# A change to a kernel

A Trainium2 kernel in raw Bass. Each change is traced through the code before it is run; then its result is given, and at the end why.

## The inputs

From the reference program:

~~~python
D_MODEL = 1024
BATCH = 1
SEQ = 512
DEPTH = 1
N_HEADS = 8
HEAD_DIM = 64
V_DIM = 2 * HEAD_DIM
QK_WIDTH = N_HEADS * 2 * HEAD_DIM
ATTN_WIDTH = N_HEADS * V_DIM
Q_BLOCK = 128
SSM_WIDTH = D_MODEL // 2
SSM_GROUP = 16
SSM_GROUPS = SSM_WIDTH // SSM_GROUP
SSM_STATE = 64
DT_MIN = 1e-3
DT_MAX = 1e-1
D_FF = 4 * D_MODEL
N_BUCKETS = 32
MAX_DISTANCE = 128
EPS = 1e-6
IN_WIDTH = 2 * QK_WIDTH + ATTN_WIDTH + SSM_WIDTH + 2 * D_MODEL
SPLITS = [QK_WIDTH, 2 * QK_WIDTH, 2 * QK_WIDTH + ATTN_WIDTH,
          2 * QK_WIDTH + ATTN_WIDTH + SSM_WIDTH,
          2 * QK_WIDTH + ATTN_WIDTH + SSM_WIDTH + D_MODEL]
kernel_name = 'hybrid_diffattn_s5_gated_block'
~~~

The reference program's inputs, by name, type and shape:

~~~text
x: float32 [1, 512, 1024]
g_mix: float32 [1, 1024]
w_in: float32 [1, 1024, 5632]
lambda_q1: float32 [1, 64]
lambda_k1: float32 [1, 64]
lambda_q2: float32 [1, 64]
lambda_k2: float32 [1, 64]
subln_g: float32 [1, 128]
rel_bias: float32 [32, 8]
ssm_a_re: float32 [1, 32, 64]
ssm_a_im: float32 [1, 32, 64]
ssm_log_dt: float32 [1, 32]
ssm_b_re: float32 [1, 32, 64, 16]
ssm_b_im: float32 [1, 32, 64, 16]
ssm_c_re: float32 [1, 32, 16, 64]
ssm_c_im: float32 [1, 32, 16, 64]
ssm_d: float32 [1, 512]
w_glu: float32 [1, 512, 2048]
w_out: float32 [1, 1024, 1024]
g_mlp: float32 [1, 1024]
w1: float32 [1, 1024, 4096]
w2: float32 [1, 4096, 1024]
g_final: float32 [1024]
~~~

## The kernel

This version passes the check below. Parts that the changes do not touch are left out, as marked.

~~~python
import math
from contextlib import ExitStack
import numpy as np
import concourse.bass as bass
from concourse import mybir
from concourse.alu_op_type import AluOpType as ALU
ACT = mybir.ActivationFunctionType
F32 = mybir.dt.float32
F32R = mybir.dt.float32r
P = 128
SEQ, D_MODEL = 512, 1024
N_HEADS, HEAD_DIM, V_DIM = 8, 64, 128
SSM_WIDTH, SSM_GROUP, SSM_GROUPS, SSM_STATE = 512, 16, 32, 64
D_FF = 4096
N_BUCKETS, MAX_DISTANCE = 32, 128
EPS = 1e-6
LAM_INIT = 0.8 - 0.6 * math.exp(-0.3 * 0)
MASKED = -1e30
TOK = SEQ // P
KT = D_MODEL // P
UT = SSM_WIDTH // P
PAIRS = SSM_GROUPS // 2
CHUNK = 8
CHUNKS = SEQ // CHUNK
TAPS = 2 * CHUNK - 1
BIAS_W = 640
SKEW = 32
BLOCKS = N_HEADS * TOK
RING = 4
U_SSM, U_V, U_GA, U_QK, U_GS, U_GLU, U_OUT, U_MLP = 0, 4, 12, 20, 36, 44, 52, 60
U_BT, U_TAPS, U_DRIVE = 10, 13, 15
# ... lines 32 to 40 left out
B_SCORE, B_WT, B_O, B_QK, B_Y, B_S, B_T = 0, 2, 3, 4, 7, 4, 4
# ... lines 42 to 49 left out
def build(nc, x, g_mix, w_in, lambda_q1, lambda_k1, lambda_q2, lambda_k2, subln_g, rel_bias,
# ... lines 51 to 54 left out
    at = {"next": base}
    def sb(name, shape, dt=F32, offset=None):
        size = 4 * int(np.prod(shape[1:]))
        if offset is None:
            offset = at["next"]
            at["next"] += (size + 31) // 32 * 32
        at[name] = offset
        return nc.alloc_sbuf_tensor_at(name, list(shape), dt, offset=offset)
    def sem(name):
        return ctx.enter_context(nc.semaphore(name))
    ident = sb("ident", [P, P])
    hT_hi = sb("hT_hi", [P, KT, SEQ], F32R)
    hT_lo = sb("hT_lo", [P, KT, SEQ], F32R)
    raw = sb("raw", [P, RING, 1024])
    w_hi = sb("w_hi", [P, RING, 1024], F32R)
    w_lo = sb("w_lo", [P, RING, 1024], F32R)
    mixA = sb("mixA", [P, TOK, D_MODEL])
    V = sb("V", [P, TOK, D_MODEL])
    u_sb = sb("u_sb", [P, TOK, SSM_WIDTH])
    u_nat = sb("u_nat", [P, CHUNK, PAIRS, SSM_GROUP])
    BT = sb("BT", [P, PAIRS, 2, P])
    UTc = sb("UTc", [P, PAIRS, P])
    CL = sb("CL", [P, 2, PAIRS, CHUNK + 1, SSM_GROUP])
    S = sb("S", [P, 2, PAIRS, CHUNKS])
    qT = sb("qT", [P, 2, SEQ])
    kT = sb("kT", [P, 2, SEQ])
    bias = sb("bias", [P, 2, SEQ])
# ... lines 82 to 93 left out
    ms = sb("ms", [P, 3, 2, TOK])
    rstd = sb("rstd", [P, 3, TOK])
# ... lines 96 to 103 left out
    eps_t = sb("eps_t", [P, 1])
# ... lines 105 to 111 left out
    oneh = sb("oneh", [N_BUCKETS, BIAS_W], offset=pt + 18432)
    frow = sb("frow", [N_HEADS, BIAS_W], offset=pt + 20992)
# ... lines 114 to 118 left out
    lamv = sb("lamv", [P, 2, 2, HEAD_DIM], offset=at["BT"])
    rb = sb("rb", [N_BUCKETS, N_HEADS], offset=at["BT"] + 1024)
    dtt = sb("dtt", [PAIRS, 2, 2], offset=at["BT"] + 1088)
    BL = sb("BL", [P, PAIRS, 2, CHUNK, SSM_GROUP], offset=at["mixA"])
# ... lines 123 to 125 left out
    bl_t = sb("bl_t", [P, 2, PAIRS, CHUNK, SSM_GROUP], offset=at["CL"])
# ... lines 127 to 130 left out
    y_rows = sb("y_rows", [P, TOK, PAIRS, 2, SSM_GROUP], offset=at["u_sb"])
    em = sb("em", [P, 2, PAIRS, CHUNKS // 2], offset=pt + 16384)
    rt = sb("rt", [P, 4, PAIRS * CHUNKS], offset=at["CL"])
# ... lines 134 to 139 stand in the diff
    gT_hi = sb("gT_hi", [P, UT, SEQ], F32R, offset=at["qT"])
    gT_lo = sb("gT_lo", [P, UT, SEQ], F32R, offset=at["bias"])
    zt = sb("zt", [P, 2, SEQ], offset=at["Pm"] + 4096)
    x2 = sb("x2", [P, TOK, D_MODEL], offset=at["BT"])
    raw2 = sb("raw2", [P, RING, 1024], offset=at["u_sb"])
    T1_w = sb("T1_w", [P, 2, 1024], offset=at["UTc"])
    xg = sb("xg", [P, TOK, 512], offset=at["UTc"])
    fa_hi = sb("fa_hi", [P, 7, TILES, 256], F32R, offset=at["mixA"])
    fa_lo = sb("fa_lo", [P, 7, TILES, 256], F32R, offset=at["S"])
    fr = sb("fr", [P, 2, SEQ], offset=at["mixA"] + 28672)
    diag = sb("diag", [P, TOK, P], offset=at["mixA"] + 28672)
    ones = sb("ones", [P, P], offset=at["mixA"] + 28672 + 2048)
    fs = sb("fs", [P, 2, 2, SEQ], offset=at["CL"])
    gfin = sb("gfin", [P, D_MODEL], offset=at["CL"] + 8192)
    fsum = sb("fsum", [P, 4, 256], offset=at["CL"] + 12288)
    whole = sb("whole", [P, 2, SEQ], offset=at["CL"] + 12288)
    junk = sb("junk", [P, 512], offset=at["wT"])
    rows_rstd = sb("rows_rstd", [P, SEQ], offset=at["wT"] + 2048)
    ps = ctx.enter_context(nc.psum_tensor("ps", [P, 8, 512], F32))
    g1_col, g2_col, d_col = cols[:, 0:KT], cols[:, KT:2 * KT], cols[:, 2 * KT:2 * KT + UT]
# ... lines 160 to 165 stand in the diff
    raw2_in = [sem(f"raw2_in{i}") for i in range(RING)]
    diag_set = sem("diag_set"); rstd_spread = sem("rstd_spread"); rows_rstd_set = sem("rows_rstd_set")
    f_sum = sem("f_sum"); w_sum = sem("w_sum"); plus_done = sem("plus_done"); whole_set = sem("whole_set"); p1_joined = sem("p1_joined"); p6_joined = sem("p6_joined")
    c12_joined = sem("c12_joined"); p7_joined = sem("p7_joined"); c22_joined = sem("c22_joined"); c21_joined = sem("c21_joined")
    consts_in = sem("consts_in"); prm_in = sem("prm_in"); gfin_in = sem("gfin_in")
    frow_out = sem("frow_out"); frow_done = sem("frow_done"); frow_mm = sem("frow_mm")
    bias_in = [sem(f"bias_in{i}") for i in range(2)]
    raw_in = [sem(f"raw_in{i}") for i in range(RING)]
# ... lines 174 to 180 stand in the diff
    gates_done = sem("gates_done"); zt_used = sem("zt_used")
    cols_turned = sem("cols_turned"); cols_copied = sem("cols_copied")
    prep = sem("prep"); lam_dots = sem("lam_dots"); args_ready = sem("args_ready")
    prm_ready = sem("prm_ready"); prm_copied = sem("prm_copied"); prep_act = sem("prep_act")
    prm_turned = sem("prm_turned")
    bb_done = sem("bb_done"); bb_spread = sem("bb_spread"); spread_set = sem("spread_set"); c_turned = sem("c_turned"); c_packed = sem("c_packed")
    u_stored = sem("u_stored"); u_loaded = sem("u_loaded"); u_paired = sem("u_paired"); ut_turned = sem("ut_turned"); ut_copied = sem("ut_copied")
    BL_done = sem("BL_done"); bt_turned = sem("bt_turned"); bt_copied = sem("bt_copied"); CL_done = sem("CL_done")
    taps_mm = sem("taps_mm"); taps_set = sem("taps_set"); taps_stored = sem("taps_stored"); toep_in = sem("toep_in")
    drive_mm = sem("drive_mm"); drive_read = sem("drive_read"); states_done = sem("states_done")
    CL_kept = sem("CL_kept"); CL_crossed = sem("CL_crossed"); S_turned = sem("S_turned")
    y_mm = sem("y_mm"); y_copied = sem("y_copied"); y_stored = sem("y_stored"); y_loaded = sem("y_loaded"); y_ordered = sem("y_ordered")
    y_turned = sem("y_turned"); gelu_done = sem("gelu_done")
    gT_hi_done = sem("gT_hi_done"); gT_lo_done = sem("gT_lo_done")
    qk_copied = sem("qk_copied")
    score_ready = sem("score_ready"); score_read = sem("score_read"); nmax_ready = sem("nmax_ready")
    exp_done = sem("exp_done"); att_step = sem("att_step"); wT_ready = sem("wT_ready")
    wT_copied = sem("wT_copied"); pv_done = sem("pv_done"); o_squared = sem("o_squared")
# ... lines 199 to 272 left out
    def qk_bank(v):
        return B_SCORE if v == 1 else B_QK
# ... lines 275 to 286 left out
    def wait_rows(eng, c, t):
        if t < TOK - 1:
            eng.wait_ge(nat_ready, (TOK - 1) * c + t + 1)
        else:
# ... lines 291 to 297 stand in the diff
                sp.wait_ge(w_lo_done, u - RING + 1)
            dst = raw[:, u % RING, :]
            src = unit_source(u)
            sp.dma_start(dst.rearrange("p (k n) -> p k n", k=src.shape[1]), src).then_inc(raw_in[u % RING], 16)
        def load_bias(h):
            if h >= 2:
                sp.wait_ge(score_read, 2 * TOK * (h - 1))
            else:
                sp.wait_ge(taps_mm, 1)
                sp.wait_ge(frow_done, 16)
# ... lines 308 to 314 stand in the diff
                         (ssm_a_im[0].rearrange("(i two) s -> i (two s)", two=2), prm[:, 1, :])):
            sp.dma_start(dst, src).then_inc(prm_in, 16)
        for src, dst in ((bass.AP(subln_g.tensor, 0, [[0, P], [1, V_DIM]]), gsub[:, :]),
                         (bass.AP(lambda_q1.tensor, 0, [[0, P], [1, HEAD_DIM]]), lamv[:, 0, 0, :]),
# ... lines 319 to 325 stand in the diff
                         (ssm_c_re[0].rearrange("(t g) h s -> (g h) t s", g=8), c_nat[:, 0, :, 1, :]),
# ... lines 327 to 332 stand in the diff
                src = bass.AP(u_dram.tensor, 256 * g2, [[CHUNK * SSM_WIDTH, CHUNKS], [SSM_WIDTH, CHUNK], [1, 256]])
                dst = u_nat[64 * g2:64 * g2 + 64, :, :, :].rearrange("p t i h -> p t (i h)")
                sp.dma_start(dst, src).then_inc(u_loaded, 16)
        def store_taps():
            sp.wait_ge(taps_set, 2 * UT)
            sp.dma_start(taps_dram.rearrange("(b p) n -> p b n", p=P), taps[:, :, :]).then_inc(taps_stored, 16)
        def load_toep():
            sp.wait_ge(drive_mm, 2)
            sp.wait_ge(taps_stored, 16)
            row = TAPS * SSM_GROUP
            for t in range(CHUNK):
                src = bass.AP(taps_dram.tensor, SSM_GROUP * (CHUNK - 1 - t),
                              [[row, SSM_GROUP], [SSM_GROUP * row, SSM_GROUPS], [1, P]])
                sp.dma_start(toep[SSM_GROUP * t:SSM_GROUP * t + SSM_GROUP, :, :], src).then_inc(toep_in, 16)
        def cross_cl():
            sp.wait_ge(CL_done, 2)
            sp.dma_start(CLx[64:128, 0, :, :], CL[0:64, 1, :, 1:CHUNK + 1, :].rearrange("p i t h -> p i (t h)")).then_inc(CL_crossed, 16)
            sp.dma_start(CLx[0:64, 1, :, :], CL[64:128, 0, :, 1:CHUNK + 1, :].rearrange("p i t h -> p i (t h)")).then_inc(CL_crossed, 16)
        def turn_states():
            sp.wait_ge(states_done, 2)
            for g2 in range(2):
                for ri in range(2):
                    sp.dma_start(Sx[64 * ri:64 * ri + 64, g2, :, :], S[64 * g2:64 * g2 + 64, ri, :, :]).then_inc(S_turned, 16)
        def move_y():
            sp.wait_ge(y_copied, UT)
            for g2 in range(2):
                dst = bass.AP(y_dram.tensor, 256 * g2, [[CHUNK * SSM_WIDTH, CHUNKS], [SSM_WIDTH, CHUNK], [1, 256]])
                src = y_sb[64 * g2:64 * g2 + 64, :, :, :].rearrange("p t i h -> p t (i h)")
# ... lines 361 to 371 stand in the diff
                store_taps()
            if u == U_QK:
                load_bias(0)
                load_bias(1)
            if u == U_QK + 1:
                load_toep()
            if u == U_QK + 2:
# ... lines 379 to 385 stand in the diff
            if u == U_OUT:
                sp.wait_ge(y_mm, UT)
                for t in range(TOK):
                    sp.dma_start(x2[:, t, :], x[0, P * t:P * t + P, :]).then_inc(x_again, 16)
                sp.dma_start(gfin[:, :], bass.AP(g_final.tensor, 0, [[0, P], [1, D_MODEL]])).then_inc(gfin_in, 16)
        def load_block(m, src):
            landed = raw_in[m] if m < RING else raw2_in[m - RING]
            sp.dma_start(raw_slot(m).rearrange("p (k n) -> p k n", k=src.shape[1]), src).then_inc(landed, 16)
        for c in range(CHUNKS_FF):
            for n in range(UPS):
                if c == 0 and n < RING:
                    sp.wait_ge(w_lo_done, U_MLP + n - RING + 1)
                elif c == 0:
                    sp.wait_ge(y_turned, UT)
                else:
                    sp.wait_ge(w_sum, 4 * c)
                    sp.wait_ge(w_lo_done, product_unit(c - 1, (2, 4, 5, 6)[n // 2], n % 2) + 1)
                load_block(n, up_source(c, n))
            for m in range(UPS):
                sp.wait_ge(w_lo_done, up_unit(c, m) + 1)
                load_block(m, down_source(c, m))
        for t in range(TOK):
            sp.wait_ge(out_ready, t + 1)
# ... lines 409 to 415 stand in the diff
        h = last_half(t) if which else 1 - last_half(t)
        return slice(512 * h, 512 * h + 512)
    def gain_rows(eng, mult, t, done):
# ... lines 419 to 421 left out
    def _(pool):
        nc.gpsimd.memset(ident[:, :], 0.0).then_inc(ident_set, 1)
        nc.gpsimd.memset(eps_t[:, :], EPS).then_inc(tiles_set, 1)
        nc.gpsimd.memset(halfpi[:, :], math.pi / 2).then_inc(tiles_set, 1)
        pool.wait_ge(ident_set, 1)
        nc.gpsimd.affine_select(out=ident[:, :], in_=ident[:, :], compare_op=ALU.not_equal, fill=1.0,
# ... lines 428 to 434 stand in the diff
        pool.wait_ge(prm_turned, 1)
        pool.wait_ge(bb_done, 2)
        nc.gpsimd.memset(bbd[:, :, :, :], 0.0).then_inc(spread_set, 1)
        nc.gpsimd.memset(taps[:, :, 0:TAPS * SSM_GROUP - P], 0.0).then_inc(spread_set, 1)
        pool.wait_ge(u_loaded, 32)
        nc.gpsimd.tensor_copy(u_pairs[:, :, :, :], u_nat[:, :, :, :].rearrange("p t i h -> p i t h")).then_inc(u_paired, 1)
# ... lines 441 to 451 left out
        for t in range(2):
            pool.wait_ge(p7_joined, t + 1)
            pool.wait_ge(plus_done, PLUS * (LAST_FF - 1) + 9 + t)
            nc.gpsimd.tensor_tensor(x2[:, 2 + t, 0:512], x2[:, 2 + t, 0:512], whole[:, t, :],
                                    ALU.add).then_inc(c21_joined, 1)
# ... lines 457 to 460 left out
    def _(act):
        def col(src):
            return src.rearrange("(k p) -> k p", p=P)
        act.wait_ge(tiles_set, 2)
        nc.scalar.activation(osq[:, 0:1], eps_t[:, :], ACT.Sqrt)
# ... lines 466 to 478 stand in the diff
        def split_hi(u):
            if u >= N_UNITS:
                return
            act.wait_ge(raw_in[u % RING], 16 * (u // RING + 1))
            if u >= RING:
                act.wait_ge(unit_used, u - RING + 1)
            nc.scalar.activation(w_hi[:, u % RING, :], raw[:, u % RING, :], ACT.Identity).then_inc(w_hi_done, 1)
        def turn_hi(g, k, gain):
            act.wait_ge(turned, KT * g + k + 1)
            kw = {} if gain is None else {"scale": gain[:, k:k + 1]}
            nc.scalar.activation(hT_hi[:, k, :], ps[:, turn_bank(g, k), :], ACT.Identity, **kw).then_inc(hT_hi_done, 1)
        split_hi(0)
# ... lines 491 to 498 stand in the diff
                act.wait_ge(prm_in, 16 * N_PRM)
                nc.scalar.activation(dtt[:, 1, :], dtt[:, 0, :], ACT.Exp).then_inc(prep_act, 1)
                act.wait_ge(args_ready, 1)
                nc.scalar.activation(prm[:, 4, :], prm[:, 2, :], ACT.Exp).then_inc(prep_act, 1)
                act.wait_ge(lam_dots, 2)
                nc.scalar.activation(nlam[:, 2:4], nlam[:, 0:2], ACT.Exp).then_inc(prep_act, 1)
            if u == 2:
                act.wait_ge(args_ready, 3)
# ... lines 507 to 512 stand in the diff
            else:
# ... lines 514 to 520 stand in the diff
            for ri in range(2):
                act.wait_ge(c_turned, ri + 1)
                for g2 in range(2):
                    rows = slice(64 * g2, 64 * g2 + 64)
                    src = ps[rows, 4 + ri, :].rearrange("p (t j g h) -> p (t j) g h", t=UT, g=2, h=SSM_GROUP)
                    nc.scalar.activation(c_pk[rows, ri, :, :], src[:, :, g2, :], ACT.Identity).then_inc(c_packed, 1)
        def copy_ut():
            for n in range(UT):
                act.wait_ge(ut_turned, n + 1)
                nc.scalar.activation(UTc[:, 4 * n:4 * n + 4, :].rearrange("p i c -> p (i c)"),
                                     ps[:, ut_bank(n), :], ACT.Identity).then_inc(ut_copied, 1)
        def keep_cl():
            act.wait_ge(CL_done, 2)
            for g2 in range(2):
                rows = slice(64 * g2, 64 * g2 + 64)
                nc.scalar.activation(CLx[rows, g2, :, :], CL[rows, g2, :, 1:CHUNK + 1, :].rearrange("p i t h -> p i (t h)"),
                                     ACT.Identity).then_inc(CL_kept, 1)
        def copy_bt(ri):
            for n in range(UT):
                act.wait_ge(bt_turned, UT * ri + n + 1)
                nc.scalar.activation(BT[:, 4 * n:4 * n + 4, ri, :],
                                     ps[:, B_S + n, :].rearrange("p (i s) -> p i s", i=4),
                                     ACT.Identity).then_inc(bt_copied, 1)
        for u in range(U_V, U_QK):
            split_hi(u + 2)
            c, last = (u - U_V) // 4, (u - U_V) % 4 == 3
            if u == U_V + 2:
                act.wait_ge(frow_out, 2)
                act.dma_start(frow_dram, frow[:, :].unsqueeze(1).to_broadcast([N_HEADS, SKEW, BIAS_W])).then_inc(frow_done, 16)
                copy_c()
            if u == U_V + 4:
# ... lines 552 to 556 left out
            if u == U_BT + 3:
                keep_cl()
            if last:
                for t in range(TOK):
# ... lines 561 to 583 stand in the diff
            for m in range(2):
                nc.scalar.activation(Pm[:, n % 2, m, 0:L], Pm[:, n % 2, m, 0:L], ACT.Exp,
                                     bias=nmx[:, n % 2, m:m + 1],
                                     accum_out=sums[:, n % 2, m:m + 1]).then_inc(exp_done, 1)
        def copy_wT(n):
# ... lines 589 to 592 left out
            nc.scalar.activation(wT[:, n % 2, 0:L], ps[:, B_WT, 0:L], ACT.Identity).then_inc(wT_copied, 1)
        def copy_y(b):
            act.wait_ge(y_mm, b + 1)
            nc.scalar.activation(y_sb[:, :, 4 * b:4 * b + 4, :].rearrange("p t i h -> p i t h"),
                                 ps[:, B_Y, :].rearrange("p (i t h) -> p i t h", i=4, t=CHUNK),
                                 ACT.Identity).then_inc(y_copied, 1)
        def square_o(h):
            act.wait_ge(pv_done, TOK * (h + 1))
            for i in range(TOK):
# ... lines 602 to 604 left out
                nc.scalar.activation(osq[:, :], ps[:, B_O, P * i:P * i + P], ACT.Square,
                                     scale=rinv[:, n % 8, 0:1],
                                     accum_out=ssq[:, i, h:h + 1]).then_inc(o_squared, 1)
# ... lines 608 to 617 stand in the diff
            exps(a + 1)
            if i == 0 and h >= 1:
                square_o(h - 1)
            if h < N_HEADS - 1:
                split_hi(U_QK + 2 * (h + 1) + i // 2 + 2)
# ... lines 623 to 629 stand in the diff
            else:
                gate_tanh(4, i)
                copy_wT(a)
                if i == 2:
                    split_hi(U_GS + 4)
                    split_hi(U_GS + 5)
# ... lines 636 to 639 left out
        square_o(N_HEADS - 1)
        act.wait_ge(o_squared, BLOCKS)
        nc.scalar.activation(ssq[:, :, :], ssq[:, :, :], ACT.Sqrt, bias=eps_t[:, :],
                             scale=1.0 / V_DIM).then_inc(rsub_step, 1)
        for u in range(U_GS + 4, U_GLU):
            split_hi(u + 2)
            if u == U_GS + 4:
# ... lines 647 to 708 left out
        def f_hi(c, n):
            q, b = n // 2, (n // 2) % 2
            act.wait_ge(f_sq, UPS * c + n + 1)
            if n % 2 == 0:
                out, src = fa_hi[:, A11, q, :], fs[:, b, 0, 0:256]
            else:
                out, src = fa_hi[:, A12:A22 + 1, q, :], fs[:, b, 1, :].rearrange("p (a t) -> p a t", a=2)
# ... lines 716 to 722 left out
        nc.scalar.activation(ms[:, 1, 1, :], ms[:, 1, 1, :], ACT.Sqrt, bias=eps_t[:, :],
                             scale=1.0 / D_MODEL).then_inc(x_rt, 1)
# ... lines 725 to 727 left out
        def scale_out(t):
            act.wait_ge(x_rstd, TOK + t + 1)
            act.wait_ge(gained, t + 1)
            nc.scalar.activation(x2[:, t, half_cols(t, 0)], x2[:, t, half_cols(t, 0)], ACT.Identity,
                                 scale=rstd[:, 2, t:t + 1]).then_inc(out_ready, 1)
        def last_stats(t):
# ... lines 734 to 737 left out
            nc.scalar.activation(ms[:, 2, 1, t:t + 1], ms[:, 2, 1, t:t + 1], ACT.Sqrt,
                                 bias=ms[:, 2, 0, t:t + 1], scale=1.0 / D_MODEL).then_inc(x_rt, 1)
        for c in range(CHUNKS_FF):
# ... lines 741 to 753 left out
            for j in range(PRODUCTS):
# ... lines 755 to 775 left out
                if c == LAST_FF and j == 5:
# ... lines 777 to 780 left out
                    nc.scalar.activation(ms[:, 2, 0, :], ms[:, 2, 0, :], ACT.Identity, bias=eps_t[:, :],
                                         scale=1.0 / D_MODEL).then_inc(x_rt, 1)
# ... lines 783 to 791 left out
    def _(dve):
# ... lines 793 to 798 left out
        TT, TS, STT = nc.vector.tensor_tensor, nc.vector.tensor_scalar, nc.vector.scalar_tensor_tensor
        def turn_lo(g, k, gain):
            dve.wait_ge(hT_hi_done, KT * g + k + 1)
            src, hi = ps[:, turn_bank(g, k), :], hT_hi[:, k, :].bitcast(F32)
            if gain is None:
                ins = TT(hT_lo[:, k, :], src, hi, ALU.subtract)
            else:
# ... lines 806 to 819 stand in the diff
        def split_lo(n=1):
            for _ in range(n):
                u = lo_next[0]
                lo_next[0] += 1
                if u == U_V:
                    dve.wait_ge(w_lo_done, U_V)
                dve.wait_ge(w_hi_done, u + 1)
                TT(w_lo[:, u % RING, :], raw[:, u % RING, :], w_hi[:, u % RING, :].bitcast(F32),
                   ALU.subtract).then_inc(w_lo_done, 1)
# ... lines 829 to 831 left out
        dt_b = dtt[:, 1, :].unsqueeze(2).to_broadcast([PAIRS, 2, SSM_STATE])
# ... lines 833 to 854 left out
        link(STT(out=prow(RED), in0=prow(TURNS), scalar=-C1, in1=prow(TH), op0=ALU.mult, op1=ALU.add))
        settle()
        link(STT(out=prow(RED), in0=prow(TURNS), scalar=-C2, in1=prow(RED), op0=ALU.mult, op1=ALU.add))
        settle()
        link(STT(out=prow(RED), in0=prow(TURNS), scalar=-C3, in1=prow(RED), op0=ALU.mult, op1=ALU.add))
# ... lines 860 to 862 left out
        STT(out=prow(ABS), in0=prow(RED), scalar=-1.0, in1=prow(RED), op0=ALU.mult,
            op1=ALU.max).then_inc(args_ready, 1)
# ... lines 865 to 875 left out
        link(TS(prow(LR), prow(LR), -1.0, None, ALU.add))
# ... lines 877 to 880 left out
        link(TT(prow(CR), prow(T0), prow(T1), ALU.add))
# ... lines 882 to 885 left out
        link(TT(prow(CI), prow(T0), prow(T1), ALU.subtract))
# ... lines 887 to 889 left out
        settle()
        nc.vector.sem_inc(prm_ready, 1)
        split_lo()
# ... lines 893 to 901 stand in the diff
        M_MAG, M_COS, M_SIN, M_CR, M_CI = (mag[:, k, :] for k in range(5))
        split_lo()
        cr = M_CR.unsqueeze(2).to_broadcast([P, PAIRS, SSM_GROUP])
        ci = M_CI.unsqueeze(2).to_broadcast([P, PAIRS, SSM_GROUP])
# ... lines 906 to 910 left out
        TT(Bb[:, 0, :, :], bt[:, 0, :, :], bt[:, 1, :, :], ALU.subtract).then_inc(bb_done, 1)
        TT(Bb[:, 1, :, :], bt[:, 2, :, :], bt[:, 3, :, :], ALU.add).then_inc(bb_done, 1)
# ... lines 913 to 973 left out
        STT(out=CL[:, 1, :, :, :], in0=CL[:, 1, :, :, :], scalar=-1.0, in1=cl_t[:, :, :, :],
            op0=ALU.mult, op1=ALU.subtract).then_inc(CL_done, 2)
# ... lines 976 to 1038 left out
        for k, (src, e) in enumerate(((in_re, er), (in_im, ei), (in_im, er), (in_re, ei))):
# ... lines 1040 to 1059 left out
        TT(S[:, 0, :, 1:], chunks(t[0]), chunks(t[2]), ALU.subtract).then_inc(states_done, 1)
        settle()
        TT(S[:, 1, :, 1:], chunks(t[1]), chunks(t[3]), ALU.add).then_inc(states_done, 1)
        def gate_a(c):
            for t in range(TOK):
                dve.wait_ge(nat_copied, TOK * (2 + c) + t + 1)
# ... lines 1066 to 1074 stand in the diff
            h, i = n // TOK, n % TOK
            L = P * (i + 1)
            dve.wait_ge(score_ready, n + 1)
# ... lines 1078 to 1080 left out
            for m in range(2):
                nc.vector.tensor_tensor_reduce(
                    out=Pm[:, n % 2, m, 0:L], in0=ps[:, score_bank(n, m), 0:L],
                    in1=bias[:, h % 2, SEQ - L:SEQ], scale=1.0, scalar=-3e38,
                    op0=ALU.add, op1=ALU.max, accum_out=mx[:, n % 2, m:m + 1]).then_inc(score_read, 1)
            dve.wait_ge(score_read, 2 * n + 2)
            TS(nmx[:, n % 2, :], mx[:, n % 2, :], -1.0, None, ALU.mult).then_inc(nmax_ready, 1)
        def post(n):
            L = P * (n % TOK + 1)
            dve.wait_ge(exp_done, 2 * n + 2)
            nc.vector.reciprocal(rinv[:, n % 8, :], sums[:, n % 2, :]).then_inc(att_step, 1)
# ... lines 1092 to 1097 left out
        def gate_o(h):
            dve.wait_ge(o_squared, TOK * (h + 1))
            for i in range(TOK):
                n = TOK * h + i
                g = mixA[:, i, V_DIM * h:V_DIM * h + V_DIM]
                STT(out=g, in0=ps[:, B_O, P * i:P * i + P], scalar=rinv[:, n % 8, 0:1], in1=g,
                    op0=ALU.mult, op1=ALU.mult).then_inc(o_gated, 1)
        dve.wait_ge(gates_done, 2 * TOK)
        for a in range(0, BLOCKS, 2):
# ... lines 1107 to 1111 left out
            if h < N_HEADS - 1:
                split_lo_to(U_QK + 2 * (h + 1) + i // 2 + 3)
            if a == BLOCKS - 6:
                split_lo_to(U_GS + 4)
            if a == BLOCKS - 2:
# ... lines 1117 to 1122 stand in the diff
                dve.wait_ge(nat_copied, TOK * (4 + c) + t + 1)
                g = mixS[:, t, 512 * c:512 * c + 512]
                TS(g, g, 0.25, 0.25, ALU.mult, ALU.add).then_inc(gates_done, 1)
        gate_s(0)
        split_lo_to(U_GS + 7)
        for k in range(UT):
            dve.wait_ge(gT_hi_done, k + 1)
            TT(gT_lo[:, k, :], yg[:, k, :], gT_hi[:, k, :].bitcast(F32), ALU.subtract).then_inc(gT_lo_done, 1)
        split_lo_to(U_GLU + 2)
        gate_s(1)
        for half in range(2):
            cols = slice(512 * half, 512 * half + 512)
            split_lo_to(U_GLU + 4 * half + 3)
            for t in range(TOK):
                n = TOK * half + t
                dve.wait_ge(nat_copied, TOK * (6 + half) + t + 1)
# ... lines 1139 to 1194 left out
        def f_lo(c, n):
            q, b = n // 2, (n // 2) % 2
            if n % 2 == 0:
                op, src = slice(A11, A11 + 1), fs[:, b, 0:1, 0:256]
            else:
                op, src = slice(A12, A22 + 1), fs[:, b, 1, :].rearrange("p (a t) -> p a t", a=2)
# ... lines 1201 to 1382 left out
    def _(pe):
        def mm3(dst, a_hi, a_lo, b_hi, b_lo, start, stop):
            nc.tensor.matmul(dst, a_hi, b_hi, start=start, stop=False)
            nc.tensor.matmul(dst, a_hi, b_lo, start=False, stop=False)
            return nc.tensor.matmul(dst, a_lo, b_hi, start=False, stop=stop)
# ... lines 1388 to 1393 left out
        def row_unit_mm(u, c, r, n_rows, hi, lo, ready, per_row, tiles=range(TOK)):
            if 0 in tiles:
                pe.wait_ge(w_lo_done, u + 1)
            for t in tiles:
                if r == 0:
                    nat_free(c, t)
                for k2 in range(2):
# ... lines 1401 to 1403 left out
                    wc = slice(512 * k2, 512 * k2 + 512)
                    tc_ = slice(P * t, P * t + P)
# ... lines 1406 to 1411 left out
        def unit_done(mm):
            mm.then_inc(unit_used, 1)
# ... lines 1414 to 1436 left out
        def turn(g, ks, src, ready, count):
            pe.wait_ge(ready, count)
            for k in ks:
                if k >= 4:
                    pe.wait_ge(hT_lo_done, KT * g + k - 3)
                elif g == 1:
                    pe.wait_ge(qk_copied, 2 * N_HEADS)
                    pe.wait_ge(nat_copied, 5 * TOK)
                    pe.wait_ge(gelu_done, UT)
                elif g == 2:
                    pe.wait_ge(hT_lo_done, 2 * KT)
                for t in range(TOK):
                    mm = nc.tensor.transpose(ps[:, turn_bank(g, k), P * t:P * t + P], src[:, t, P * k:P * k + P],
                                             ident[:, :])
                mm.then_inc(turned, 1)
# ... lines 1452 to 1461 stand in the diff
            if t == 0:
# ... lines 1463 to 1483 stand in the diff
                    mm.then_inc(u_ready, 1)
        def turn_prm():
            pe.wait_ge(prm_ready, 1)
            pe.wait_ge(u_copied, 1)
            for n, row in enumerate((4, 5, 6, 15, 16)):
# ... lines 1489 to 1506 stand in the diff
                mm.then_inc(c_turned, 1)
        def turn_u():
# ... lines 1509 to 1515 stand in the diff
                    pe.wait_ge(c_packed, 2 * n - 2)
                for j in range(4):
                    mm = nc.tensor.transpose(ps[:, ut_bank(n), P * j:P * j + P], u_pairs[:, 4 * n + j, :, :].rearrange("p t h -> p (t h)"),
                                             ident[:, :])
                mm.then_inc(ut_turned, 1)
        def turn_bl(ri):
            pe.wait_ge(BL_done, ri + 1)
            for n in range(UT):
# ... lines 1524 to 1527 left out
                for j in range(4):
                    mm = nc.tensor.transpose(ps[:, B_S + n, P * j:P * j + P],
# ... lines 1530 to 1542 left out
        def drive():
            pe.wait_ge(bt_copied, 2 * UT)
            pe.wait_ge(taps_set, 1)
            for ri in range(2):
                for i in range(PAIRS):
                    for g2 in range(2):
                        half = slice(64 * g2, 64 * g2 + 64)
# ... lines 1550 to 1553 left out
        def readouts(b):
# ... lines 1555 to 1561 left out
            for i in range(4 * b, 4 * b + 4):
                for g2 in range(2):
                    half = slice(64 * g2, 64 * g2 + 64)
                    nc.tensor.matmul(ps[half, B_Y, P * (i % 4):P * (i % 4) + P], UTc[:, i, half],
                                     toep[:, 2 * i + g2, :], start=True, stop=False, tile_position=(0, 64 * g2))
                for g2 in range(2):
                    half = slice(64 * g2, 64 * g2 + 64)
                    mm = nc.tensor.matmul(ps[half, B_Y, P * (i % 4):P * (i % 4) + P], Sx[:, g2, i, :],
                                          CLx[:, g2, i, :], start=False, stop=True, tile_position=(0, 64 * g2))
            mm.then_inc(y_mm, 1)
        def turn_y():
            pe.wait_ge(y_ordered, TOK)
            pe.wait_ge(y_copied, UT)
            for k in range(UT):
                if turn_y_bank(k) in (B_QK, B_Y):
                    pe.wait_ge(nat_copied, 5 * TOK)
# ... lines 1578 to 1581 left out
                    mm = nc.tensor.transpose(ps[:, turn_y_bank(k), P * t:P * t + P], rows, ident[:, :])
                mm.then_inc(y_turned, 1)
        for u in range(U_V, U_QK):
# ... lines 1585 to 1591 stand in the diff
                turn_u()
            if u == U_BT:
                turn_bl(0)
            if u == U_BT + 1:
# ... lines 1596 to 1598 left out
            if u == U_DRIVE:
                drive()
        def qk_part(v, part):
            u = U_QK + v
            if part == 0:
                pe.wait_ge(w_lo_done, u + 1)
                if v == 1:
                    pe.wait_ge(nat_copied, 3 * TOK + 1)
                elif v:
                    pe.wait_ge(qk_copied, 1 if v == 2 else v)
# ... lines 1609 to 1646 left out
        def gate_tile(t):
            nat_free(4, t)
            for r in range(4):
                u = U_GS + r
                pe.wait_ge(w_lo_done, u + 1)
                for k2 in range(2):
                    k = 2 * r + k2
                    tc_, wc = slice(P * t, P * t + P), slice(512 * k2, 512 * k2 + 512)
# ... lines 1655 to 1786 left out
~~~

## The check

Each version is built for the chip and then run in the instruction-level simulator with its race detector on. The run must end, and the outputs must be finite and agree with the reference within bounds. A version can fail by a data race, a semaphore race, a deadlock, NaN or inf, wrong values, a read of memory that it has not written, or a refusal by the build. The simulator fills memory that was never written with NaN and refuses most reads of bytes that still belong to an earlier tile. The race detector takes semaphore waits and drains, with what follows from them, as order. Queue order serves between TensorE's matmuls and transposes, except in the row-tile case below; on another engine it does not order a compute instruction's write after an earlier compute instruction's read, whatever the distance. It also counts as data races, when nothing orders them, two engines on one PSUM bank and 32-partition quadrant, reads included; two matmuls from different row tiles of one tiling mode into one bank and quadrant; and two Pool instructions in which different Q7 cores both read or both write the same 16 partitions, the cores being counted from each operand's start partition. A wait on an engine's compute instruction covers its earlier compute instructions. Most reads of SBUF or PSUM bytes last written under another tensor's name are refused, padding included.

## Change 1, to the kernel above

~~~diff
--- before.py
+++ after.py
@@ -134,6 +134,7 @@
     CLx = sb("CLx", [P, 2, PAIRS, CHUNK * SSM_GROUP], offset=at["u_sb"])
     Sx = sb("Sx", [P, 2, PAIRS, CHUNKS], offset=at["CL"] + 8192)
     y_sb = sb("y_sb", [P, CHUNK, PAIRS, SSM_GROUP], offset=at["CL"])
+    rows0 = sb("rows0", [P, SEQ], offset=at["u_nat"])
     y_nat = sb("y_nat", [P, TOK, SSM_WIDTH], offset=at["u_nat"])
     yg = sb("yg", [P, UT, SEQ], offset=at["CL"])
     mixS = sb("mixS", [P, TOK, D_MODEL], offset=at["V"])
@@ -160,6 +161,7 @@
     u_dram = nc.dram_tensor("u_dram", [SEQ, SSM_WIDTH], F32, kind="Internal").ap()
     y_dram = nc.dram_tensor("y_dram", [SEQ, SSM_WIDTH], F32, kind="Internal").ap()
     taps_dram = nc.dram_tensor("taps_dram", [SSM_WIDTH, TAPS * SSM_GROUP], F32, kind="Internal").ap()
+    rstd_dram = nc.dram_tensor("rstd_dram", [SEQ], F32, kind="Internal").ap()
     frow_dram = nc.dram_tensor("frow_dram", [N_HEADS, SKEW, BIAS_W], F32, kind="Internal").ap()
     x_in = [sem(f"x_in{t}") for t in range(TOK)]; cols_in = sem("cols_in"); x_again = sem("x_again")
     out_stored = sem("out_stored")
@@ -174,7 +176,7 @@
     w_hi_done = sem("w_hi_done"); w_lo_done = sem("w_lo_done"); unit_used = sem("unit_used")
     ident_set = sem("ident_set"); tiles_set = sem("tiles_set")
     x_squared = sem("x_squared"); x_sq = sem("x_sq"); ms_sum = sem("ms_sum")
-    scale_ready = sem("scale_ready"); x_rt = sem("x_rt"); x_rstd = sem("x_rstd"); x_scaled = sem("x_scaled")
+    scale_ready = sem("scale_ready"); x_rt = sem("x_rt"); x_rstd = sem("x_rstd"); rstd_out = sem("rstd_out"); rows0_in = sem("rows0_in"); w0_part = sem("w0_part"); onehot_in = sem("onehot_in")
     turned = sem("turned"); hT_hi_done = sem("hT_hi_done"); hT_lo_done = sem("hT_lo_done")
     u_ready = sem("u_ready"); u_copied = sem("u_copied")
     nat_ready = sem("nat_ready"); nat_copied = sem("nat_copied"); nat_added = sem("nat_added")
@@ -291,7 +293,9 @@
             eng.wait_ge(unit_used, last_unit(c) + 1)
     @block.sync
     def _(sp):
-        for t in range(TOK):
+        sp.dma_start(rb[:, :], rel_bias).then_inc(onehot_in, 16)
+        sp.dma_start(oneh[:, :], onehot).then_inc(onehot_in, 16)
+        def load_x(t):
             sp.dma_start(mixA[:, t, :], x[0, P * t:P * t + P, :]).then_inc(x_in[t], 16)
         def load_raw(u):
             if u >= RING:
@@ -308,7 +312,11 @@
             for p0 in range(0, P, SKEW):
                 src = bass.AP(frow_dram.tensor, h * SKEW * BIAS_W + P - 1 - p0, [[BIAS_W - 1, SKEW], [1, SEQ]])
                 sp.dma_start(bias[p0:p0 + SKEW, h % 2, :], src).then_inc(bias_in[h % 2], 16)
-        for u in range(RING):
+        for t in range(TOK - 1):
+            load_x(t)
+        load_raw(0)
+        load_x(TOK - 1)
+        for u in range(1, RING):
             load_raw(u)
         for src, dst in ((ssm_log_dt[0].rearrange("(i two) -> i two", two=2), dtt[:, 0, :]),
                          (ssm_a_re[0].rearrange("(i two) s -> i (two s)", two=2), prm[:, 0, :]),
@@ -319,7 +327,6 @@
                          (bass.AP(lambda_k1.tensor, 0, [[0, P], [1, HEAD_DIM]]), lamv[:, 0, 1, :]),
                          (bass.AP(lambda_q2.tensor, 0, [[0, P], [1, HEAD_DIM]]), lamv[:, 1, 0, :]),
                          (bass.AP(lambda_k2.tensor, 0, [[0, P], [1, HEAD_DIM]]), lamv[:, 1, 1, :]),
-                         (rel_bias, rb[:, :]), (onehot, oneh[:, :]),
                          (ssm_b_re[0].rearrange("(i two) s h -> (two s) i h", two=2), b_nat[:, 0, :, :]),
                          (ssm_b_im[0].rearrange("(i two) s h -> (two s) i h", two=2), b_nat[:, 1, :, :]),
                          (ssm_c_re[0].rearrange("(t g) h s -> (g h) t s", g=8), c_nat[:, 0, :, 0, :]),
@@ -327,6 +334,13 @@
                          (ssm_c_im[0].rearrange("(t g) h s -> (g h) t s", g=8), c_nat[:, 1, :, 0, :]),
                          (ssm_c_im[0].rearrange("(t g) h s -> (g h) t s", g=8), c_nat[:, 1, :, 1, :])):
             sp.dma_start(dst, src).then_inc(consts_in, 16)
+        sp.wait_ge(x_rstd, TOK)
+        for t in range(TOK):
+            sp.dma_start(rstd_dram[P * t:P * t + P].unsqueeze(1), rstd[:, 0, t:t + 1]).then_inc(rstd_out, 16)
+        def load_rows0():
+            sp.wait_ge(u_paired, 1)
+            sp.wait_ge(rstd_out, 16 * TOK)
+            sp.dma_start(rows0[:, :], bass.AP(rstd_dram.tensor, 0, [[0, P], [1, SEQ]])).then_inc(rows0_in, 16)
         def load_u():
             sp.wait_ge(u_stored, 16)
             for g2 in range(2):
@@ -361,11 +375,14 @@
                 sp.dma_start(dst, src).then_inc(y_stored, 16)
         def load_y():
             sp.wait_ge(y_stored, 32)
+            sp.wait_ge(qk_copied, 2 * N_HEADS)
             sp.dma_start(y_nat[:, :, :], y_dram.rearrange("(t p) n -> p t n", p=P)).then_inc(y_loaded, 16)
         for u in range(RING, U_MLP):
             load_raw(u)
             if u == U_V + 5:
                 load_u()
+            if u == U_DRIVE - 1:
+                load_rows0()
             if u == U_DRIVE + 1:
                 cross_cl()
             if u == U_QK - 1:
@@ -379,7 +396,7 @@
                 turn_states()
             if u == U_QK + 15:
                 move_y()
-            if u == U_GS:
+            if u == U_GS + 3:
                 load_y()
             if U_QK + 6 <= u < U_QK + 6 + 2 * (N_HEADS - 2) and u % 2 == 0:
                 load_bias((u - U_QK - 6) // 2 + 2)
@@ -409,7 +426,7 @@
             sp.wait_ge(out_ready_hi, t + 1)
             sp.dma_start(out[0, P * t:P * t + P, :], x2[:, t, :]).then_inc(out_stored, 16)
         sp.wait_ge(out_stored, 16 * TOK)
-    N_PRM, N_CONST, N_COLS = 3, 13, 3
+    N_PRM, N_CONST, N_COLS = 3, 11, 3
     def last_half(t):
         return 1 if t < 2 else 0
     def half_cols(t, which):
@@ -428,7 +445,8 @@
                                 base=0, pattern=[[-1, P]], channel_multiplier=1).then_inc(ident_set, 1)
         nc.gpsimd.memset(powers[:, 0, 0, :], 1.0).then_inc(tiles_set, 1)
         nc.gpsimd.memset(powers[:, 0, 1, :], 0.0).then_inc(tiles_set, 1)
-        for u in range(U_V):
+        pool.wait_ge(w_lo_done, 1)
+        for u in range(1, U_V):
             pool.wait_ge(w_hi_done, u + 1)
             nc.gpsimd.tensor_tensor(w_lo[:, u % RING, :], raw[:, u % RING, :],
                                     w_hi[:, u % RING, :].bitcast(F32), ALU.subtract).then_inc(w_lo_done, 1)
@@ -466,13 +484,12 @@
         for src, dst in ((col(g_mix[0]), cols_nat[0:KT, :]), (col(g_mlp[0]), cols_nat[KT:2 * KT, :]),
                          (col(ssm_d[0]), cols_nat[2 * KT:, :])):
             act.dma_start(dst, src).then_inc(cols_in, 16)
-        for t in range(TOK):
+        def square_x(t):
             act.wait_ge(x_in[t], 16)
             nc.scalar.activation(V[:, t, :], mixA[:, t, :], ACT.Square,
                                  accum_out=ms[:, 0, 0, t:t + 1]).then_inc(x_squared, 1)
-            act.wait_ge(x_squared, t + 1)
-            nc.scalar.activation(ms[:, 0, 1, t:t + 1], ms[:, 0, 0, t:t + 1], ACT.Sqrt, bias=eps_t[:, :],
-                                 scale=1.0 / D_MODEL).then_inc(x_rt, 1)
+        square_x(0)
+        square_x(1)
         act.wait_ge(cols_turned, 1)
         nc.scalar.activation(cols[:, :], ps[:, turn_bank(0, KT - 1), 0:2 * KT + UT],
                              ACT.Identity).then_inc(cols_copied, 1)
@@ -491,8 +508,13 @@
         act.wait_ge(cols_copied, 1)
         for k in range(KT):
             turn_hi(0, k, g1_col)
-            if k == 2:
+            if k == 3:
                 split_hi(1)
+        square_x(2)
+        square_x(3)
+        act.wait_ge(x_squared, TOK)
+        nc.scalar.activation(ms[:, 0, 1, :], ms[:, 0, 0, :], ACT.Sqrt, bias=eps_t[:, :],
+                             scale=1.0 / D_MODEL).then_inc(x_rt, TOK)
         for u in range(U_SSM, U_V):
             split_hi(u + 2)
             if u == 0:
@@ -507,6 +529,7 @@
                 nc.scalar.activation(prm[:, 6, :], prm[:, 8, :], ACT.Sin).then_inc(prep_act, 1)
                 nc.scalar.activation(prm[:, 5, :], prm[:, 9, :], ACT.Sin, bias=halfpi[0:PAIRS, :],
                                      scale=-1.0).then_inc(prep_act, 1)
+        act.wait_ge(x_rstd, TOK)
         for t in range(TOK):
             if t < TOK - 1:
                 act.wait_ge(u_ready, t + 1)
@@ -514,7 +537,7 @@
                 act.wait_ge(unit_used, U_V)
             nc.scalar.activation(u_sb[:, t, :].rearrange("p (g i h) -> p i g h", g=2, i=PAIRS),
                                  ps[:, B_S + t, :].rearrange("p (i g h) -> p i g h", g=2, i=PAIRS),
-                                 ACT.Identity).then_inc(u_copied, 1)
+                                 ACT.Identity, scale=rstd[:, 0, t:t + 1]).then_inc(u_copied, 1)
         act.wait_ge(u_copied, TOK)
         act.dma_start(u_dram.rearrange("(t p) n -> p t n", p=P), u_sb[:, :, :]).then_inc(u_stored, 16)
         def copy_c():
@@ -561,23 +584,12 @@
                     wait_rows(act, c, t)
                     if c < 2:
                         nc.scalar.activation(V[:, t, 512 * c:512 * c + 512], ps[:, t, :],
-                                             ACT.Identity).then_inc(nat_copied, 1)
+                                             ACT.Identity, scale=rstd[:, 0, t:t + 1]).then_inc(nat_copied, 1)
                     else:
                         if c == 2:
                             act.wait_ge(bt_turned, 2 * UT)
                         nc.scalar.activation(mixA[:, t, 512 * (c - 2):512 * (c - 1)], ps[:, t, :], ACT.Tanh,
-                                             scale=0.5).then_inc(nat_copied, 1)
-        def copy_qk(v):
-            act.wait_ge(unit_used, U_QK + v + 1)
-            h = v // 2
-            if h >= 2:
-                act.wait_ge(score_ready, TOK * (h - 1))
-            if v == 0:
-                act.wait_ge(states_done, 2)
-                act.wait_ge(frow_done, 16)
-            dst = (qT, kT)[v % 2][:, h % 2, :]
-            nc.scalar.activation(dst, ps[:, qk_bank(v), :], ACT.Identity,
-                                 scale=(HEAD_DIM ** -0.5 if v % 2 == 0 else 1.0)).then_inc(qk_copied, 1)
+                                             scale=rstd[:, 1, t:t + 1]).then_inc(nat_copied, 1)
         def exps(n):
             L = P * (n % TOK + 1)
             act.wait_ge(nmax_ready, n + 1)
@@ -608,10 +620,9 @@
         def gate_tanh(c, t):
             wait_rows(act, c, t)
             nc.scalar.activation(mixS[:, t, 512 * (c - 4):512 * (c - 3)], ps[:, gate_bank(c, t), :], ACT.Tanh,
-                                 scale=0.5).then_inc(nat_copied, 1)
+                                 scale=rstd[:, 1, t:t + 1]).then_inc(nat_copied, 1)
         for v in range(2):
             split_hi(U_QK + v + 2)
-            copy_qk(v)
         for a in range(0, BLOCKS, 2):
             h, i = a // TOK, a % TOK
             exps(a)
@@ -623,7 +634,6 @@
                 if a == BLOCKS - 6:
                     split_hi(U_GS + 2)
                 copy_wT(a)
-                copy_qk(2 * (h + 1) + i // 2)
                 if a == BLOCKS - 6:
                     split_hi(U_GS + 3)
                 copy_wT(a + 1)
@@ -806,14 +816,24 @@
                 ins = STT(out=hT_lo[:, k, :], in0=src, scalar=gain[:, k:k + 1], in1=hi,
                           op0=ALU.mult, op1=ALU.subtract)
             ins.then_inc(hT_lo_done, 1)
-        for t in range(TOK):
-            dve.wait_ge(x_rt, t + 1)
-            nc.vector.reciprocal(rstd[:, 0, t:t + 1], ms[:, 0, 1, t:t + 1]).then_inc(x_rstd, 1)
-            dve.wait_ge(x_rstd, t + 1)
-            TS(mixA[:, t, :], mixA[:, t, :], rstd[:, 0, t:t + 1], None, ALU.mult).then_inc(x_scaled, 1)
+        dve.wait_ge(frow_mm, 1)
+        TS(frow[:, 0:512], ps[0:N_HEADS, 5, :], 1.0, None, ALU.mult).then_inc(frow_out, 1)
+        TS(frow[:, 512:BIAS_W], ps[0:N_HEADS, 6, 0:BIAS_W - 512], 0.0, MASKED, ALU.mult, ALU.add).then_inc(frow_out, 1)
+        def split_first(half):
+            cs = slice(512 * half, 512 * half + 512)
+            dve.wait_ge(w_hi_done, 1)
+            TT(w_lo[:, 0, cs], raw[:, 0, cs], w_hi[:, 0, cs].bitcast(F32),
+               ALU.subtract).then_inc(w_lo_done if half else w0_part, 1)
+        split_first(0)
         dve.wait_ge(cols_copied, 1)
-        for k in range(KT):
+        turn_lo(0, 0, g1_col)
+        split_first(1)
+        for k in range(1, KT):
             turn_lo(0, k, g1_col)
+        dve.wait_ge(x_rt, TOK)
+        nc.vector.reciprocal(rstd[:, 0, :], ms[:, 0, 1, :]).then_inc(x_rstd, TOK - 1)
+        dve.wait_ge(x_rstd, TOK - 1)
+        TS(rstd[:, 1, :], rstd[:, 0, :], 0.5, None, ALU.mult).then_inc(x_rstd, 1)
         def prow(i):
             return prm[:, i, :]
         lo_next = [U_V]
@@ -893,9 +913,6 @@
         dve.wait_ge(prm_turned, 1)
         nc.vector.tensor_copy(mag[:, :, :].rearrange("p a i -> p (a i)"), ps[:, 4, 0:5 * PAIRS]).then_inc(prm_copied, 1)
         dve.wait_ge(prm_copied, 1)
-        dve.wait_ge(frow_mm, 1)
-        TS(frow[:, 0:512], ps[0:N_HEADS, 5, :], 1.0, None, ALU.mult).then_inc(frow_out, 1)
-        TS(frow[:, 512:BIAS_W], ps[0:N_HEADS, 6, 0:BIAS_W - 512], 0.0, MASKED, ALU.mult, ALU.add).then_inc(frow_out, 1)
         link(TT(nlam[:, 0:1], nlam[:, 3:4], nlam[:, 2:3], ALU.subtract))
         settle()
         link(TS(nlam[:, 0:1], nlam[:, 0:1], -LAM_INIT, None, ALU.add))
@@ -1066,9 +1083,23 @@
                 g = mixA[:, t, 512 * c:512 * c + 512].rearrange("p (h v) -> p h v", v=V_DIM)
                 STT(out=g, in0=g, scalar=1.0, in1=gsub[:, :].unsqueeze(1).to_broadcast([P, 4, V_DIM]),
                     op0=ALU.add, op1=ALU.mult).then_inc(gates_done, 1)
+        def copy_qk(v):
+            h = v // 2
+            if v == 0:
+                dve.wait_ge(states_done, 2)
+                dve.wait_ge(frow_done, 16)
+                dve.wait_ge(rows0_in, 16)
+            dve.wait_ge(unit_used, U_QK + v + 1)
+            if h >= 2:
+                dve.wait_ge(score_ready, TOK * (h - 1))
+            dst, src = (qT, kT)[v % 2][:, h % 2, :], ps[:, qk_bank(v), :]
+            STT(out=dst, in0=src, scalar=HEAD_DIM ** -0.5 if v % 2 == 0 else 1.0, in1=rows0[:, :],
+                op0=ALU.mult, op1=ALU.mult).then_inc(qk_copied, 1)
         split_lo_to(U_QK + 2)
         gate_a(0)
+        copy_qk(0)
         split_lo_to(U_QK + 3)
+        copy_qk(1)
         gate_a(1)
         split_lo_to(U_QK + 4)
         def pre(n):
@@ -1117,6 +1148,8 @@
                 split_lo_to(U_GS + 6)
             if i == 0 and h >= 1:
                 gate_o(h - 1)
+            if h < N_HEADS - 1:
+                copy_qk(2 * (h + 1) + i // 2)
         gate_o(N_HEADS - 1)
         def gate_s(c):
             for t in range(TOK):
@@ -1452,10 +1485,16 @@
         def turn_x(t, k):
             return nc.tensor.transpose(ps[:, turn_bank(0, k), P * t:P * t + P], mixA[:, t, P * k:P * k + P],
                                        ident[:, :])
+        pe.wait_ge(onehot_in, 32)
+        nc.tensor.matmul(ps[0:N_HEADS, 5, :], rb[:, :], oneh[:, 0:512], start=True, stop=True)
+        nc.tensor.matmul(ps[0:N_HEADS, 6, 0:BIAS_W - 512], rb[:, :], oneh[:, 512:BIAS_W], start=True,
+                         stop=True).then_inc(frow_mm, 1)
         pe.wait_ge(ident_set, 2)
         for t in range(TOK):
-            pe.wait_ge(x_scaled, t + 1)
-            for k in range(KT - 1):
+            pe.wait_ge(x_in[t], 16)
+            for k in (0, 3, 4, 5, 6, 1, 2) if t == 0 else range(KT) if t == TOK - 1 else range(KT - 1):
+                if t == 0 and k == 1:
+                    pe.wait_ge(frow_out, 2)
                 mm = turn_x(t, k)
                 if t == TOK - 1:
                     mm.then_inc(turned, 1)
@@ -1463,21 +1502,30 @@
                 pe.wait_ge(cols_in, 16 * N_COLS)
                 nc.tensor.transpose(ps[:, turn_bank(0, KT - 1), 0:2 * KT + UT], cols_nat[:, :],
                                     ident[0:2 * KT + UT, 0:2 * KT + UT]).then_inc(cols_turned, 1)
-        pe.wait_ge(cols_copied, 1)
-        for t in range(TOK):
-            mm = turn_x(t, KT - 1)
-        mm.then_inc(turned, 1)
-        for u in range(U_SSM, U_V):
+            if t == TOK - 2:
+                pe.wait_ge(cols_copied, 1)
+                for t0 in range(TOK - 1):
+                    turn_x(t0, KT - 1)
+        def drive_input(u, t, k):
+            tc_, wc = slice(P * t, P * t + P), slice(512 * (k % 2), 512 * (k % 2) + 512)
+            return mm3(ps[:, B_S + t, :], hT_hi[:, k, tc_], hT_lo[:, k, tc_], w_hi[:, u, wc], w_lo[:, u, wc],
+                       k == 0, k == KT - 1)
+        for k in range(2):
+            if k:
+                pe.wait_ge(w_lo_done, 1)
+            else:
+                pe.wait_ge(w0_part, 1)
+            for t in range(TOK):
+                pe.wait_ge(hT_lo_done, max(t, k) + 1)
+                mm = drive_input(U_SSM, t, k)
+        unit_done(mm)
+        for u in range(U_SSM + 1, U_V):
             pe.wait_ge(w_lo_done, u + 1)
             for t in range(TOK):
-                if u == U_SSM:
-                    pe.wait_ge(hT_lo_done, t + 1)
                 for k in (2 * u, 2 * u + 1):
                     if t == 0:
                         pe.wait_ge(hT_lo_done, k + 1)
-                    tc_, wc = slice(P * t, P * t + P), slice(512 * (k % 2), 512 * (k % 2) + 512)
-                    mm = mm3(ps[:, B_S + t, :], hT_hi[:, k, tc_], hT_lo[:, k, tc_], w_hi[:, u, wc], w_lo[:, u, wc],
-                             k == 0, k == KT - 1)
+                    mm = drive_input(u, t, k)
                 if t == TOK - 1:
                     unit_done(mm)
                 elif u == U_V - 1:
@@ -1489,18 +1537,12 @@
                 mm = nc.tensor.transpose(ps[:, 4, PAIRS * n:PAIRS * n + PAIRS], prm[:, row, :],
                                          ident[0:PAIRS, 0:PAIRS])
             mm.then_inc(prm_turned, 1)
-        def bias_row():
-            pe.wait_ge(consts_in, 16 * N_CONST)
-            pe.wait_ge(u_copied, 3)
-            nc.tensor.matmul(ps[0:N_HEADS, 5, :], rb[:, :], oneh[:, 0:512], start=True, stop=True)
-            nc.tensor.matmul(ps[0:N_HEADS, 6, 0:BIAS_W - 512], rb[:, :], oneh[:, 512:BIAS_W], start=True,
-                             stop=True).then_inc(frow_mm, 1)
         def turn_c():
             for ri in range(2):
                 if ri == 0:
                     pe.wait_ge(prm_copied, 1)
                 else:
-                    pe.wait_ge(frow_out, 2)
+                    pe.wait_ge(u_copied, 2)
                 for ut in range(UT):
                     mm = nc.tensor.transpose(ps[:, 4 + ri, P * ut:P * ut + P],
                                              c_nat[:, ri, ut, :, :].rearrange("p a s -> p (a s)"), ident[:, :])
@@ -1509,7 +1551,7 @@
             pe.wait_ge(u_paired, 1)
             for n in range(UT):
                 if n == 0:
-                    pe.wait_ge(frow_out, 2)
+                    pe.wait_ge(u_copied, 3)
                 elif n == 1:
                     pe.wait_ge(u_copied, TOK)
                 else:
@@ -1585,7 +1627,6 @@
             row_unit_mm(u, (u - U_V) // 4, (u - U_V) % 4, 4, hT_hi, hT_lo, None, 0)
             if u == U_V:
                 turn_prm()
-                bias_row()
             if u == U_V + 1:
                 turn_c()
             if u == U_V + 3:
~~~

### Trace

1. The hunks in order.
- Allocation: `rows0` [P,512] at `at["u_nat"]`.
- DRAM and semaphores: `rstd_dram`, `rstd_out`, `rows0_in`, `w0_part`, `onehot_in` are new; `x_scaled` goes.
- SP start: `rb` and `oneh` load first, x tiles and raw 0 are reordered, and both leave `consts_in`.
- SP middle: rstd goes to DRAM, `load_rows0` runs at u=14, and `load_y` moves to U_GS+3 with a `qk_copied` wait.
- `N_CONST` goes from 13 to 11.
- Pool: `w_lo` 0 moves to DVE.
- ACT: squares are split around `turn_hi`, there is one Sqrt, and the copies of u, V and gates take a rstd scale. `copy_qk` leaves.
- DVE: frow copies come first, then `split_first`, one reciprocal, the half rstd in `rstd[:,1]`, and `copy_qk` by STT.
- PE: the one-hot matmuls in banks 5 and 6 come first, x is turned unscaled, the drive input is reordered, and `bias_row` is removed.

2. Constants count. The remaining list is gsub 1, lamv 4, b_nat 2, c_nat 4, which is 11 and equals `N_CONST`. The other two give `onehot_in` 32, the value PE awaits. This agrees.

3. Does `turn_c` still have an order after the c_nat loads? `bias_row` carried `pe.wait_ge(consts_in, 16 * N_CONST)`, and the printed `turn_c` has none. ACT waits `lam_dots` 2, whose producer reads lamv. The loads share one semaphore, so only its full count proves lamv landed. ACT then issues the Sin activations that DVE needs before `prm_ready`, and PE waits `pe.wait_ge(prm_ready, 1)` in `turn_prm`. The producer's own wait is left out, but the chain leads to the full count. No fault is shown.

4. Start-up banks. `B_S` is 4, and the waits match `turn_bank(0,k)` = 4,5,6,7,0,1,2,3, though its definition is left out. At t=0 PE turns k=0,3,4,5,6 and waits `frow_out` 2 before k=1 and k=2, so DVE has read banks 5 and 6. Bank 3 holds the cols transposes until `cols_copied`, which PE awaits at t=2 before turning k=7 for t0=0..2. At t=3, `range(KT)` posts `turned` 1..8. ACT reaches `cols_copied` after x tiles 0 and 1 only, so there is no cycle.

5. Unit 0. DVE posts `w0_part` after columns 0:512 and `w_lo_done` 1 after 512:1024. PE with k=0 reads 0:512 and with k=1 reads 512:1024. The waits `max(t, k) + 1` give 1,2,3,4 then 2,2,3,4, so hT of k is ready and bank 4+t is free. Pool starts unit 1 after `w_lo_done` 1, so the counts stay at 4 for `U_V`.

6. Norm counts. `x_rt` rises by 4 from one Sqrt issued after `x_squared` 4. `x_rstd` rises by 3, DVE waits 3, then 1 more makes 4. The later wait `TOK + t + 1` is unchanged. The scalings are right in value: u and V take rstd, the gates rstd/2, and q and k the per-column row, since tokens lie along the free dimension there.

7. Bank reuse after `bias_row`. `turn_c` ri=1 uses bank 5 and waits `u_copied` 2. `turn_u` waits 3, then 4, then `c_packed` 2 and 4. This matches banks 6, 7, 4, 5, if `ut_bank` (left out) is so.

8. `copy_qk` on DVE: one PSUM input and one SBUF input are legal for VectorE (the Trainium skill's PSUM page allows one PSUM tensor input). `score_ready` TOK*(h-1) covers the reads of the buffer of head h-2. `copy_qk(0)` follows `gate_a(0)`, whose last wait is `nat_copied` 12, so earlier ACT work is ordered too.

9. Who owns the bytes of `rows0`? `u_sb` is [P,4,512], 8192 bytes, and the next allocation is `u_nat`, 8*16*16*4 = 8192 bytes. Nothing is left out between them. So `u_nat` starts at `u_sb` + 8192. `CLx = sb("CLx", [P, 2, PAIRS, CHUNK * SSM_GROUP], offset=at["u_sb"])` holds 2*16*128*4 = 16384 bytes, so `CLx[:, 1]` is exactly the bytes of `u_nat`. `rows0`, 2048 bytes at `u_nat`, is the same memory as `CLx[:, 1, 0:4, :]`.

10. Do their lifetimes part? `keep_cl` at u=13 writes `CLx[rows, g2, :, :]` for g2=1, partitions 64..127, after `CL_done` 2. `cross_cl` at u=16 issues a DMA to `CLx[0:64, 1, :, :]`, also after `CL_done` 2. `load_rows0` at u=14 waits `u_paired` 1 and `rstd_out` 64, then writes all 128 partitions of `rows0`. The readouts read CLx during attention, up to `y_mm` 4. DVE reads `rows0` in `copy_qk` from v=0 to v=15. Both are live at once.

11. Is there at least an order between the writes? After `load_rows0`, SP runs `load_raw(15)` (`w_lo_done` 12) and `load_raw(16)` (`w_lo_done` 13), then `cross_cl`. The only printed waiter on `rows0_in` is DVE in `copy_qk(0)`, which needs `unit_used` 21. So nothing by u=16 waits for the `rows0` DMA. The Trainium skill's DMA page says two DMAs on one queue are not ordered without the completion semaphore. The two writes to partitions 0..63 are unordered on every schedule.

12. Later consequences. Even with some order, one party finds foreign bytes: `copy_qk` finds CLx data in `rows0`, or `readouts` finds `rows0` data in CLx. That would be a refused read, but it comes after the writes. `load_y` waits `qk_copied` 16, so `y_nat` over `rows0` is fine.

13. Weighing. The certain fault is the overlap of `rows0` with `CLx[:, 1]`. It is first met as unordered writes, the `rows0` DMA against `cross_cl`, before the first read of `rows0`. The foreign-name read ranks second. The forecast is a data race in SBUF.

Verdict before the run: it fails with a data race (chance of passing: 4 in 100).

### Result

The version failed with a data race.

~~~text
RaceCondition: Single-core race (core 0)
WRITE(rows0_119) without proper synchronization with prior op WRITE(cl_t_109) which is DVE instruction #99, but this WRITE is only synchronized with DVE instructions through #97. The current op is SDMA packets on HWDGE queue of SP (qSPDynamicHW) engines 0,1,2,3,4,5,6,7,8,9,10,11,12,13,14,15 (#41 on engine 0).
Prior Instruction I-1928 : DVE TensorTensor out=[dt.float32@cl_t_109_set:[[2304, 128], [1, 2304]]] in=[dt.float32@c_pk_93_set+256:[[512, 128], [16, 16], [0, 9], [1, 16]], dt.float32@powers_69_set+16:[[288, 128], [1, 16], [32, 9], [0, 16]]] op=AluOpType.mult  update:S[prep]++1
Current Instruction I-200 :  SP DMACopy wait:S[rstd_out]>=64 out=[dt.float32@rows0_119_set:[[512, 128], [1, 512]]] in=[dt.float32@rstd_dram_set:[[0, 128], [1, 512]]] queue=qSPDynamicHW mode=Copy oob_is_err=True cce_op=AluOpType.bypass single_packet=False ant_dge_precooked=True  update:S[rows0_in]+=16
~~~

## Trying a fix

The `rows0` DMA, I-200, has no order after I-1928, DVE instruction #99, which writes `cl_t`; its waits reach only #97. The left-out offset of `cl_t` likely is `u_sb`: its 2304 floats, 9216 bytes, then run 1024 bytes into `u_nat`, where the new line puts `rows0`. `load_rows0` at `U_DRIVE - 1` waits only `u_paired` and `rstd_out`. A wait alone cannot cure this, because `CLx[:, 1]` holds the same bytes for the readouts while `copy_qk` reads `rows0`. A repair needs 2048 bytes free through attention. `CL` has 18432; `Sx`, `y_sb` and `rt` end by byte 16384, so its tail fits. The load must follow every reader of `CL`: `CL_kept`, `CL_crossed` and the taps matmuls, which `store_taps` and `load_bias` wait for.

~~~diff
--- before.py
+++ after.py
@@ -135,5 +135,5 @@
     Sx = sb("Sx", [P, 2, PAIRS, CHUNKS], offset=at["CL"] + 8192)
     y_sb = sb("y_sb", [P, CHUNK, PAIRS, SSM_GROUP], offset=at["CL"])
-    rows0 = sb("rows0", [P, SEQ], offset=at["u_nat"])
+    rows0 = sb("rows0", [P, SEQ], offset=at["CL"] + 16384)
     y_nat = sb("y_nat", [P, TOK, SSM_WIDTH], offset=at["u_nat"])
     yg = sb("yg", [P, UT, SEQ], offset=at["CL"])
@@ -339,5 +339,6 @@
             sp.dma_start(rstd_dram[P * t:P * t + P].unsqueeze(1), rstd[:, 0, t:t + 1]).then_inc(rstd_out, 16)
         def load_rows0():
-            sp.wait_ge(u_paired, 1)
+            sp.wait_ge(CL_kept, 2)
+            sp.wait_ge(CL_crossed, 32)
             sp.wait_ge(rstd_out, 16 * TOK)
             sp.dma_start(rows0[:, :], bass.AP(rstd_dram.tensor, 0, [[0, P], [1, SEQ]])).then_inc(rows0_in, 16)
@@ -382,6 +383,4 @@
             if u == U_V + 5:
                 load_u()
-            if u == U_DRIVE - 1:
-                load_rows0()
             if u == U_DRIVE + 1:
                 cross_cl()
@@ -391,4 +390,5 @@
                 load_bias(0)
                 load_bias(1)
+                load_rows0()
             if u == U_QK + 1:
                 load_toep()
~~~

The tail of `CL` is 18432 - 16384 = 2048 bytes, exactly `rows0`, and no printed tensor writes it between the load and `copy_qk(15)`. The load now follows both kinds of copy out of `CL` and the taps. Its waits are met before unit 21 is needed, so `load_raw(21)` and `split_lo_to(U_QK + 2)` should not deadlock. The risks are a left-out tensor or reader on that tail, and a second fault behind this one, perhaps in the early `frow` or in `copy_qk`. Chance of passing: 73 in 100.

The patched version passed the check.

The patched version passed in the simulator and was not run on a chip. The patch cures the fault: `rows0` has bytes of its own through attention, which ends the clash with `CLx` too. It gives up the early load, since `rows0` now waits until `U_QK`. In `load_y` the wait for `qk_copied` and the place at `U_GS + 3` guarded the old address and remain as unneeded order. The offset of `cl_t` was a guess at a left-out line.

## Why change 1 failed

The deciding rule is the check's: only semaphore waits and drains, with what follows from them, order a DMA's write after another engine's write to the same bytes. Before the change no `rows0` lay there; the next printed tenant, `CLx`, is written only after `CL_done` 2, and so after DVE's work on `cl_t`.

A chip would be harmed (not run). At the old address `CLx[:, 1]` and `rows0` are needed at the same time, so the copies of q and k or the readouts would use foreign bytes whichever write lands last.

The trace in hindsight. The forecast of a data race was right. Steps 9 to 11 decided it: they found `rows0` placed on bytes still in use and its DMA without a sufficient wait. The overlap with `CLx` is real, but the message names another tenant of those bytes, `cl_t`, whose allocation is left out.

Step 13 called the fault first met as the `rows0` DMA against `cross_cl`; the reported pair has DVE's write of `cl_t` instead.

Step 3 rested on a left-out wait, step 4 on `turn_bank` and step 7 on `ut_bank`. The patched version retains these parts and passed, which settles those doubts for the simulator. It has neither the `CLx` overlap nor the foreign-name read of step 12.

To carry over. When a new buffer is laid over old ones, list every tensor that covers any of its bytes, temporaries included. On the bytes they share, the load must be ordered after the last access of each earlier tenant, and the first write of each later tenant after the last read of the new buffer. Where lifetimes overlap, the buffer needs another address.
